# A change to a kernel

A Trainium2 kernel in Tile. Each change is traced through the code before it is run; then its result is given, and at the end why.

## The inputs

From the reference program:

~~~python
D_MODEL = 1024
BATCH = 1
SEQ = 1024
DEPTH = 1
N_HEADS = 8
QK_NOPE_DIM = 64
QK_ROPE_DIM = 32
V_HEAD_DIM = 64
Q_LORA_RANK = 384
KV_LORA_RANK = 256
ROPE_BASE = 10000.0
Q_BLOCK = 128
QK_DIM = QK_NOPE_DIM + QK_ROPE_DIM
ATTN_WIDTH = N_HEADS * V_HEAD_DIM
CONV_CHANNELS = 512
CONV_KERNEL = 31
N_GROUPS = 4
EXPERTS_PER_GROUP = 8
TOP_K_IN_GROUP = 2
D_EXPERT = 128
EPS = 1e-6
SPLIT_POINTS = tuple(int(v) for v in np.cumsum([Q_LORA_RANK, KV_LORA_RANK, QK_ROPE_DIM, 2 * CONV_CHANNELS]))
IN_COLS = Q_LORA_RANK + KV_LORA_RANK + QK_ROPE_DIM + 2 * CONV_CHANNELS + 2 * D_MODEL
kernel_name = "hybrid_mla_conformer_hmoe_adaln"
_drawn_inputs = setup_inputs
def setup_inputs(seed: int = 0) -> dict:
    key = jax.random.key(seed)
    ks = iter(jax.random.split(key, 32))
    L, D = DEPTH, D_MODEL
    def nrm(shape, scale):
        return jax.random.normal(next(ks), shape, jnp.float32) * scale
    x = nrm((BATCH, SEQ, D), 1.0)
    c = nrm((BATCH, D), 1.0)
    offsets = jax.random.randint(next(ks), (BATCH, 1), 0, 1024, dtype=jnp.int32)
    positions = offsets + jnp.arange(SEQ, dtype=jnp.int32)[None, :]
    G, E, F = N_GROUPS, EXPERTS_PER_GROUP, D_EXPERT
    return {
        "x": x, "c": c, "positions": positions,
        "ada_w": nrm((L, D, 6 * D), 0.5 * D ** -0.5),
        "ada_b": nrm((L, 6 * D), 0.02),
        "norm1_g": 1.0 + nrm((L, D), 0.02),
        "norm2_g": 1.0 + nrm((L, D), 0.02),
        "w_in": nrm((L, D, IN_COLS), D ** -0.5),
        "q_norm_g": 1.0 + nrm((L, Q_LORA_RANK), 0.02),
        "w_uq": nrm((L, Q_LORA_RANK, N_HEADS * QK_DIM), Q_LORA_RANK ** -0.5),
        "kv_norm_g": 1.0 + nrm((L, KV_LORA_RANK), 0.02),
        "w_ukv": nrm((L, KV_LORA_RANK, N_HEADS * (QK_NOPE_DIM + V_HEAD_DIM)), KV_LORA_RANK ** -0.5),
        "w_o_attn": nrm((L, ATTN_WIDTH, D), ATTN_WIDTH ** -0.5),
        "conv_w": nrm((L, CONV_KERNEL, CONV_CHANNELS), CONV_KERNEL ** -0.5),
        "conv_b": nrm((L, CONV_CHANNELS), 0.02),
        "conv_ln_g": 1.0 + nrm((L, CONV_CHANNELS), 0.02),
        "conv_ln_b": nrm((L, CONV_CHANNELS), 0.02),
        "w_conv_out": nrm((L, CONV_CHANNELS, D), CONV_CHANNELS ** -0.5),
        "w_out": nrm((L, D, D), D ** -0.5),
        "router_group_w": nrm((L, D, G), D ** -0.5),
        "router_group_b": nrm((L, G), 0.01),
        "router_expert_w": nrm((L, D, G * E), D ** -0.5),
        "router_expert_b": nrm((L, G * E), 0.01),
        "expert_w_gate": nrm((L, G, E, D, F), D ** -0.5),
        "expert_w_up": nrm((L, G, E, D, F), D ** -0.5),
        "expert_w_down": nrm((L, G, E, F, D), F ** -0.5),
        "final_norm_g": 1.0 + nrm((D,), 0.02),
    }
def setup_inputs(seed=0):
    import zlib
    import numpy as np
    out = dict(_drawn_inputs(seed))
    spreads = {}
    factors = {'ada_b': 3.121,
     'norm1_g': 8.0,
     'norm2_g': 5.187,
     'q_norm_g': 8.0,
     'w_uq': 2.967,
     'kv_norm_g': 8.0,
     'conv_b': 8.0,
     'conv_ln_g': 8.0,
     'conv_ln_b': 8.0,
     'router_group_b': 8.0,
     'router_expert_b': 8.0,
     'final_norm_g': 2.799}
    for name, (base, spread) in spreads.items():
        noise = np.random.default_rng([zlib.crc32(name.encode()), seed]).standard_normal(out[name].shape)
        drawn = base * np.exp(spread * noise) if base else spread * noise
        out[name] = __import__('jax').numpy.asarray(drawn.astype(out[name].dtype))
    for name, factor in factors.items():
        out[name] = (out[name] * factor).astype(out[name].dtype)
    return out
~~~

## The kernel

This version passes the check below. Parts that the changes do not touch are left out, as marked.

~~~python
import math
from contextlib import ExitStack
from fractions import Fraction
import numpy as np
import concourse.bass as bass
import concourse.tile as tile
from concourse import mybir
from concourse.bass import ds
from concourse.masks import make_identity
from concourse._compat import with_exitstack
F32 = mybir.dt.float32
F32R = mybir.dt.float32r
BF16 = mybir.dt.bfloat16
I32 = mybir.dt.int32
U32 = mybir.dt.uint32
AF = mybir.ActivationFunctionType
OP = mybir.AluOpType
AX = mybir.AxisListType
PSUM = bass.MemoryType.PSUM
DRAM = bass.MemoryType.DRAM
P = 128
T = 1024
D = 1024
NT = T // P
KD = D // P
H = 8
DN = 64
DR = 32
DQ = DN + DR
DV = 64
QL = 384
KL = 256
CC = 512
CK = 31
NG = 4
NE = 8
E = NG * NE
F = 128
EPS = 1e-6
ROPE_BASE = 10000.0
SCALE = DQ ** -0.5
NEG = -1.0e30
PAD = 1048576.0
@with_exitstack
def hybrid_layer(ctx: ExitStack, tc: tile.TileContext, x, c, positions, ada_w, ada_b, norm1_g,
# ... lines 46 to 50 left out
    V, A, G, PE, SY = nc.vector, nc.scalar, nc.gpsimd, nc.tensor, nc.sync
# ... lines 52 to 56 left out
    out2 = out[0]
    def open_pool(name, side=None, space=None, bufs=1):
        kw = dict(name=name, bufs=bufs, reuse_waits="tile")
        if side:
            kw["side"] = side
        if space is not None:
            kw["space"] = space
        st = ExitStack()
        return st.enter_context(tc.tile_pool(**kw)), st
# ... lines 66 to 70 left out
    def bank(name, tag, bufs):
        return psum.tile([P, 512], F32, name=name, tag=tag, bufs=bufs)
    def ps_mm(name):
        return bank(name, "mm", 4)
    def ps_tr(name):
        return bank(name, "tr", 2)
    def ps_o(name):
        return bank(name, "o", 2)
    adascr = dram.tile([32, P], F32, name="adascr")
    gscr = dram.tile([16, P, T], F32, name="gscr")
    mscr = dram.tile([KD, P, T], F32, name="mscr")
    lscr = dram.tile([T, QL + KL + DR], F32, name="lscr")
    xscr = dram.tile([T, D], F32, name="xscr")
    yscr = dram.tile([T, D], F32, name="yscr")
    def f32(ap):
        return ap.bitcast(F32)
    def mm3(ps, lh, ll, rh, rl, first, last):
        PE.matmul(ps, lh, rh, start=first, stop=False)
        PE.matmul(ps, lh, rl, start=False, stop=False)
        PE.matmul(ps, ll, rh, start=False, stop=last)
    def rsqrt_steps(dst, h, scale, eps):
# ... lines 92 to 94 left out
        V.tensor_single_scalar(di, h.bitcast(I32), 1, op=OP.arith_shift_right)
# ... lines 96 to 98 left out
        for _ in range(3):
            tmp = consts.tile([P, w], F32, name="nwt", tag=f"nwt{w}", bufs=2)
# ... lines 101 to 109 left out
    def run(steps):
        for _ in steps:
            pass
    def rsqrt(dst, h, scale, eps):
        run(rsqrt_steps(dst, h, scale, eps))
    def interleave(*streams):
        streams = [iter(a) for a in streams]
        while streams:
            streams = [a for a in streams if next(a, StopIteration) is not StopIteration]
    ident = consts.tile([P, P], F32, name="ident")
    make_identity(nc, ident)
    pro, pro_s = open_pool("pro", "right")
    iota_i = pro.tile([P, P], I32, name="iota_i", tag="md", bufs=2)
    G.iota(iota_i, pattern=[[1, P]], base=0, channel_multiplier=0)
    iota_f = consts.tile([P, P], F32, name="iota_f")
    V.tensor_copy(iota_f, iota_i)
    pidx_i = consts.tile([P, 1], I32, name="pidx_i")
    G.iota(pidx_i, pattern=[[0, 1]], base=0, channel_multiplier=1)
    pidx = consts.tile([P, 1], F32, name="pidx")
    V.tensor_copy(pidx, pidx_i)
    tri = consts.tile([P, P], BF16, name="tri")
    V.tensor_scalar(tri, iota_f, pidx, None, op0=OP.is_gt)
    ones_b = consts.tile([P, P], BF16, name="ones_b")
    V.memset(ones_b, 1.0)
    ones_c = consts.tile([P, 1], F32, name="ones_c")
    V.memset(ones_c, 1.0)
    cnt4 = consts.tile([P, NG], F32, name="cnt4")
    V.tensor_scalar(cnt4, iota_f[:, :NG], -1.0, float(NG), op0=OP.mult, op1=OP.add)
    cnt8 = consts.tile([P, NE], F32, name="cnt8")
    V.tensor_scalar(cnt8, iota_f[:, :NE], -1.0, float(NE), op0=OP.mult, op1=OP.add)
    R_N1, R_AB, R_N2, R_QG, R_KG, R_CB, R_LG, R_LB, NR = 0, 8, 56, 64, 67, 69, 73, 77, 81
    c_sb = pro.tile([P, KD], F32, name="c_sb")
    rows = pro.tile([P, P], F32, name="rows")
    for r0, ap, n in ((R_N1, norm1_g[0], 8), (R_AB, ada_b[0], 48), (R_N2, norm2_g[0], 8),
                      (R_QG, q_norm_g[0], 3), (R_KG, kv_norm_g[0], 2), (R_CB, conv_b[0], 4),
                      (R_LG, conv_ln_g[0], 4), (R_LB, conv_ln_b[0], 4)):
        G.dma_start(rows[r0:r0 + n, :], ap.rearrange("(k p) -> k p", p=P))
    cwr = pro.tile([CK, CC], F32, name="cwr")
    G.dma_start(cwr, conv_w[0])
    pos_i = pro.tile([P, NT], I32, name="pos_i")
    G.dma_start(pos_i, positions[0].rearrange("(t p) -> p t", p=P))
    cols = consts.tile([P, NR], F32, name="cols")
    cw = consts.tile([P, 4, CK], F32, name="cw")
    def column_vectors():
        pt = ps_tr("pcols")
        PE.transpose(pt[:, :NR], rows[:NR, :], ident[:NR, :NR])
        V.tensor_copy(cols, pt[:, :NR])
    def conv_columns():
        pt = ps_tr("pcw")
        for j in range(4):
            PE.transpose(pt[:, j * CK:(j + 1) * CK], cwr[:, j * P:(j + 1) * P], ident[:CK, :CK])
        A.activation(cw.rearrange("p a b -> p (a b)"), pt[:, :4 * CK], AF.Copy, scale=0.5)
    NF = DR // 2
    cosT = consts.tile([P, NT, NF], F32, name="cosT", tag="cosT")
    sinT = consts.tile([P, NT, NF], F32, name="sinT", tag="sinT")
    TWO_PI = Fraction("6.28318530717958647692528676655900576839433879875021164194988918461563")
    def pieces(x, bits, n):
        out_ = []
        for _ in range(n):
            v = Fraction(2) ** (math.floor(math.log2(x)) + 1 - bits)
            v *= x // v
            out_.append(float(v))
            x -= v
        return out_
    def rotary():
        W = NT * NF
        pos_f = pro.tile([P, NT], F32, name="pos_f")
        V.tensor_copy(pos_f, pos_i)
        invf = pro.tile([P, NF], F32, name="invf")
# ... lines 179 to 183 left out
        MAGIC = 12582912.0
        def nearest(dst, src, unit, scale=None):
            if scale is None:
                V.tensor_scalar(dst, src, MAGIC * unit, None, op0=OP.add)
            else:
                V.tensor_scalar(dst, src, scale, MAGIC * unit, op0=OP.mult, op1=OP.add)
            V.tensor_scalar(dst, dst, MAGIC * unit, None, op0=OP.subtract)
# ... lines 191 to 204 left out
        def wrap():
            nearest(r, a, 1.0, 1.0 / (2.0 * math.pi))
            for v in parts:
                V.scalar_tensor_tensor(a, r, -v, a, op0=OP.mult, op1=OP.add)
        wrap()
        nearest(r, tt, 1.0)
        V.tensor_tensor(tt, tt, r, op=OP.subtract)
# ... lines 212 to 218 left out
    cact = consts.tile([P, KD], F32, name="cact")
    def silu_c():
        cs_t = pro.tile([P, KD], F32, name="cs_t")
        A.activation(cs_t, c_sb, AF.Tanh, scale=0.5)
        V.scalar_tensor_tensor(cact, cs_t, 1.0, c_sb, op0=OP.add, op1=OP.mult)
        V.tensor_scalar_mul(cact, cact, 0.5)
    mdiag = consts.tile([P, NT, P], BF16, name="mdiag")
    vflag = consts.tile([1, 1], I32, name="vflag")
    phi = consts.tile([P, NT], F32, name="phi")
    plo = consts.tile([P, NT], F32, name="plo")
    def int_halves(hi, lo, src, tmp):
        V.tensor_single_scalar(tmp, src, 16, op=OP.arith_shift_right)
        V.tensor_copy(hi, tmp)
        V.tensor_single_scalar(tmp, src, 65535, op=OP.bitwise_and)
        V.tensor_copy(lo, tmp)
    def later_than(dst, bhi, blo, i, tmp):
        V.tensor_scalar(tmp, bhi, phi[:, i:i + 1], 65536.0, op0=OP.subtract, op1=OP.mult)
        V.scalar_tensor_tensor(tmp, blo, plo[:, i:i + 1], tmp, op0=OP.subtract, op1=OP.add)
        V.tensor_scalar(dst, tmp, 0.0, NEG, op0=OP.is_gt, op1=OP.mult)
    pos_row = bass.AP(tensor=positions.tensor, offset=positions.offset, ap=[[0, P], [1, T]])
    def masks(pool, tag, bufs):
        it = pro.tile([P, NT], I32, name="pos_t")
        int_halves(phi, plo, pos_i, it)
        pb = pool.tile([P, T], I32, name="posb", tag=tag, bufs=bufs)
        SY.dma_start(pb, pos_row)
        pr = pro.tile([1, 2, NT], F32, name="pos_r")
# ... lines 245 to 247 left out
        pd = pro.tile([1, NT], F32, name="pos_d")
        V.tensor_tensor(pd[:, :NT - 1], pr[:, 1, 1:], pr[:, 0, :NT - 1], op=OP.is_le)
        V.tensor_reduce(vflag, pd[:, :NT - 1], axis=AX.X, op=OP.max)
        bhi = pool.tile([P, T], F32, name="posbh", tag=tag, bufs=bufs)
        blo = pool.tile([P, T], F32, name="posbl", tag=tag, bufs=bufs)
        bt = pool.tile([P, T], I32, name="posbt", tag=tag, bufs=bufs)
        int_halves(bhi, blo, pb, bt)
        for i in range(NT):
            sl = slice(i * P, (i + 1) * P)
            tmp = pro.tile([P, P], F32, name=f"md{i}", tag="md", bufs=2)
            later_than(mdiag[:, i], bhi[:, sl], blo[:, sl], i, tmp)
    hpool, hpool_s = open_pool("hpool", "left")
    hT = [[hpool.tile([P, KD, 512], F32R, name=f"hT{n}{s}") for s in "hl"] for n in range(2)]
# ... lines 261 to 263 left out
    ada = consts.tile([P, 48], F32, name="ada")
    s1 = consts.tile([P, KD], F32, name="s1")
    ms = consts.tile([P, NT], F32, name="ms")
    rstd = consts.tile([P, NT], F32, name="rstd")
    xn = {}
    def buf4(shape, name, dt=F32):
        return sb.tile(shape, dt, name=name, tag="xt", bufs=4)
    def buf3(shape, name):
        return sb.tile(shape, F32, name=name, tag="b4", bufs=3)
    xts = {}
    def x_load(t):
        xts[t] = buf4([P, D], f"x{t}")
        SY.dma_start(xts[t], x2[t * P:(t + 1) * P, :])
    def x_square(t):
        n, i = divmod(t, 4)
        A.activation(hT[n][1][:, 2 * i:2 * i + 2].rearrange("p a b -> p (a b)"), xts[t], AF.Square,
                     accum_out=ms[:, t:t + 1])
    def x_scales(t0, t1):
        for t in range(t0, t1):
            V.tensor_scalar_mul(xts[t], xts[t], rstd[:, t:t + 1])
            yield
    def x_norm(t0, t1):
        yield from rsqrt_steps(rstd[:, t0:t1], ms[:, t0:t1], 1.0 / D, EPS)
        yield
        yield from x_scales(t0, t1)
    def x_trans(n, k):
        p = ps_tr(f"xT{n}{k}")
        for i in range(4):
            PE.transpose(p[:, i * P:(i + 1) * P], xts[4 * n + i][:, k * P:(k + 1) * P], ident)
        xn[n, k] = sb.tile([P, 512], F32, name=f"xn{n}{k}", tag="xn", bufs=8)
        return p
    def x_trans2(k, t):
        p = ps_tr(f"xT{k}{t}")
        for i in range(4):
            kk, tt = k + i // 2, t + i % 2
            PE.transpose(p[:, i * P:(i + 1) * P], xts[tt][:, kk * P:(kk + 1) * P], ident)
        for i in range(2):
            if t == 0:
                xn[0, k + i] = sb.tile([P, 512], F32, name=f"xn0{k + i}", tag="xn", bufs=8)
            A.copy(xn[0, k + i][:, t * P:(t + 2) * P], p[:, i * 2 * P:(i + 1) * 2 * P])
    adaw = ada_w[0].rearrange("(p k) (b n) -> p k b n", k=KD, b=6)
    adaw_ = {}
    def ada_load(j):
        if j % 3 == 2:
            adaw_[j] = [buf3([P, 4, 2, P], f"ad{j}{q}") for q in range(2)]
        else:
            adaw_[j] = [cvp.tile([P, 4, 2, P], F32, name=f"ad{j}{q}", tag="ca", bufs=4) for q in range(2)]
        for q in range(2):
            for b in range(2):
                SY.dma_start(adaw_[j][q][:, :, b], adaw[:, 4 * q:4 * q + 4, b, j * P:(j + 1) * P])
    ada_acc = {}
    KS, AK = 7, ()
    def ada_accs(j):
        if j not in ada_acc:
            ada_acc[j] = [pool.tile([P, 2, P], F32, name=f"ac{j}{i}", tag=tag, bufs=2)
                          for i, (pool, tag) in enumerate(((sb, "ac"), (sa, "th")))]
        return ada_acc[j]
    def ada_steps(j, k0, k1):
        acc = ada_accs(j)[0]
        for k in range(k0, k1):
            w, c1 = adaw_[j][k // 4][:, k % 4], cact[:, k:k + 1]
            if k == k0:
                V.tensor_scalar(acc, w, c1, 0.0, op0=OP.mult, op1=OP.add)
            else:
                V.scalar_tensor_tensor(acc, w, c1, acc, op0=OP.mult, op1=OP.add)
            yield
    def ada_pool(j):
        acc = ada_accs(j)[1]
        for k in range(KS, KD):
            w, c1 = adaw_[j][k // 4][:, k % 4], cact[:, k:k + 1]
            to = acc if k == KS else w
            if k in AK:
                A.activation(to, w, AF.Copy, scale=c1)
            else:
                G.tensor_scalar(to, w, c1, 0.0, op0=OP.mult, op1=OP.add)
            if k > KS:
                G.tensor_tensor(acc, acc, w, op=OP.add)
    def ada_products(j):
        yield from ada_steps(j, 0, KS)
        V.tensor_tensor(ada_acc[j][0], ada_acc[j][0], ada_acc[j][1], op=OP.add)
    ada_ps = {}
    def ada_sum(j):
        ada_ps[j] = ps_o(f"pf{j}")
        for b in range(2):
            PE.matmul(ada_ps[j][:, b:b + 1], ada_acc[j][0][:, b], ones_c, start=True, stop=True)
    def first_half(j):
        yield
        p = ada_ps[j]
        av = ada.rearrange("p (b k) -> p b k", k=KD)
        V.tensor_tensor(av[:, 0:2, j], p[:, 0:2],
                        cols[:, R_AB:R_AB + 16].rearrange("p (b k) -> p b k", k=KD)[:, :, j], op=OP.add)
        yield
        V.scalar_tensor_tensor(s1[:, j:j + 1], ada[:, 8 + j:9 + j], 1.0, cols[:, R_N1 + j:R_N1 + j + 1],
                               op0=OP.add, op1=OP.mult)
        yield
        V.tensor_scalar(xn[0, j], xn[0, j], s1[:, j:j + 1], ada[:, j:j + 1], op0=OP.mult, op1=OP.add)
    def ada_block(b):
        acc = sb.tile([P, D], F32, name=f"acc{b}", tag="acc", bufs=1)
        for k in range(KD):
            w = sb.tile([P, D], F32, name=f"aw{b}{k}", tag="aw", bufs=4)
# ... lines 364 to 373 left out
    def lo_part(lo, full, hi):
        G.tensor_tensor(lo, full, f32(hi), op=OP.subtract)
    def h_lo(n, k):
        lo_part(hT[n][1][:, k], xn[n, k], hT[n][0][:, k])
    def w_split(w, hi, lo):
        A.copy(hi, w)
        lo_part(lo, w, hi)
    def wtile(name, src, split=True):
        w = sa.tile([P, KD, P], F32, name=name, tag="raw", bufs=3)
        SY.dma_start(w, src.rearrange("(k p) n -> p k n", p=P))
        hi = sa.tile([P, KD, P], F32R, name=name + "h", tag="wh", bufs=4)
        lo = sa.tile([P, KD, P], F32R, name=name + "l", tag="wl", bufs=4)
        if split:
            w_split(w, hi, lo)
            return hi, lo
        return w, hi, lo
    def w_cols(name, col, split=True):
        return wtile(name, w_in2[:, col:col + P], split)
    def proj_k(p, w, n, k):
        mm3(p, w[0][:, k], w[1][:, k], hT[n][0][:, k], hT[n][1][:, k], k == 0, k == KD - 1)
    def proj(w, n, name):
        p = ps_mm(name)
        for k in range(KD):
            proj_k(p, w, n, k)
        return p
    C0 = QL + KL + DR
    UW = T + CK - 1
    u, cacc = [], []
    for j in range(4):
        ut = cvp.tile([P, UW], F32, name=f"u{j}", tag="cu", bufs=4)
        G.memset(ut[:, :CK - 1], 0.0)
        u.append(ut)
    def glu(j, n, pa, pb):
        th = sa.tile([P, 512], F32, name=f"th{j}{n}", tag="th", bufs=2)
        A.activation(th, pb, AF.Tanh, scale=0.5)
        V.scalar_tensor_tensor(u[j][:, CK - 1 + n * 512:CK - 1 + (n + 1) * 512], th, 1.0, pa,
                               op0=OP.add, op1=OP.mult)
    def conv_w2(j, split=True):
        return w_cols(f"wa{j}", C0 + j * P, split), w_cols(f"wb{j}", C0 + CC + j * P, split)
    order_s = ExitStack()
    order_s.enter_context(tc.manual_schedule(engines={mybir.EngineType.SP}))
# ... lines 415 to 443 left out
    def first_products(n, k):
        for i in range(2):
            proj_k(pp0[n][i], cvw[0][i], n, k)
    def second_half(k):
        p = x_trans(1, k)
        A.activation(xn[1, k], p, AF.Identity, scale=s1[:, k:k + 1], bias=ada[:, k:k + 1])
        A.copy(hT[1][0][:, k], xn[1, k])
        h_lo(1, k)
    halves = {4: (0,), 5: (1, 2), 6: (3, 4), 7: (5, 6), 8: (7,)}
    squares = {2: (4, 5), 3: (6, 7)}
    POOL = {1: (1,), 2: (2,), 3: (3, 4), 4: (5,), 5: (6,), 6: (7,)}
# ... lines 455 to 497 left out
    def conv_taps(j, k0, k1):
        if k0 == 0:
            cacc.append(cvp.tile([P, UW], F32, name=f"cacc{j}", tag="ca", bufs=4))
        a = cacc[j][:, :T]
        for k in range(k0, k1):
            if k == 0:
                V.tensor_scalar(a, u[j][:, :T], cw[:, j, 0:1], cols[:, R_CB + j:R_CB + j + 1],
                                op0=OP.mult, op1=OP.add)
            else:
                V.scalar_tensor_tensor(a, u[j][:, k:k + T], cw[:, j, k:k + 1], a,
                                       op0=OP.mult, op1=OP.add)
# ... lines 509 to 511 left out
    NL = QL + KL + DR
    sl, sl_s = open_pool("sl", "right")
    wl = []
    for k in range(KD):
        w = sa.tile([P, NL], F32, name=f"wl{k}", tag="raw", bufs=3)
        SY.dma_start(w, w_in2[k * P:(k + 1) * P, :NL])
        hi = sl.tile([P, NL], F32R, name=f"wlh{k}")
        lo = sl.tile([P, NL], F32R, name=f"wll{k}")
        A.copy(hi, w)
        G.tensor_tensor(lo, w, f32(hi), op=OP.subtract)
        wl.append((hi, lo))
    for t in range(NT):
        n, i = divmod(t, 4)
        z = sa.tile([P, NL], F32, name=f"z{t}", tag="th", bufs=2)
# ... lines 526 to 534 left out
    s2row = consts.tile([P, 32], F32, name="s2row")
    def ada_rest():
        V.tensor_copy(s2row[:, 0:16], ada[:, 16:32])
        V.scalar_tensor_tensor(s2row[:, 16:24], ada[:, 32:40], 1.0, cols[:, R_N2:R_N2 + 8],
                               op0=OP.add, op1=OP.mult)
        V.tensor_copy(s2row[:, 24:32], ada[:, 40:48])
        p = ps_o("pada")
        PE.transpose(p[:32, :P], s2row, ident)
        r = sb.tile([32, P], F32, name="adar", tag="lt", bufs=4)
        V.tensor_copy(r, p[:32, :P])
        SY.dma_start(adascr, r)
    bst = consts.tile([P, NT, 6], F32, name="bst")
    mv = consts.tile([P, NT, 2], F32, name="mv")
    vv = consts.tile([P, NT], F32, name="vv")
    cs = []
    def conv_stats():
        tokn = [sb.tile([P, CC], F32, name=f"tokn{t}", tag="xn", bufs=8) for t in range(NT)]
# ... lines 552 to 563 left out
        for j in range(4):
            ch = cvp.tile([P, T], F32R, name=f"csh{j}", tag="cu", bufs=4)
            cl = cvp.tile([P, T], F32R, name=f"csl{j}", tag="ca", bufs=4)
            cs.append((ch, cl))
        return tokn
    def conv_act(n, tokn):
        for j in range(4):
# ... lines 571 to 574 left out
            xg = sb.tile([P, 512], F32, name=f"xg{j}{n}", tag="lt", bufs=4)
            V.tensor_scalar(xg, p, cols[:, R_LG + j:R_LG + j + 1], cols[:, R_LB + j:R_LB + j + 1],
                            op0=OP.mult, op1=OP.add)
            th = sb.tile([P, 512], F32, name=f"ct{j}{n}", tag="lt", bufs=4)
# ... lines 579 to 583 left out
    for m in range(16):
        w = w_cols(f"wg{m}", C0 + 2 * CC + m * P)
        for n in range(2):
            p = proj(w, n, f"pg{m}{n}")
            gt = sa.tile([P, 512], F32, name=f"gt{m}{n}", tag="gt", bufs=2)
# ... lines 589 to 603 left out
    sp, sp_s = open_pool("sp", "left")
    ctx.enter_context(sp_s)
    slot_of = {}
    def slot(name, i, shape, dt=F32):
        pool, n_ = slot_of[i]
        return pool.tile(shape, dt, name=name, tag=n_, bufs=1)
    def add_slots(letter, pool, n_):
        for i in range(n_):
            slot_of[f"{letter}{i}"] = (pool, f"{letter}{i}")
    add_slots("S", sp, 18)
    lp, lp_s = open_pool("lp", "left")
    latT = [[lp.tile([P, 5, 512], F32R, name=f"lat{n}{s}") for s in "hl"] for n in range(2)]
    def rope(eng, dst, src, cosb, sinb, tmp):
        a, b = tmp[:, 0], tmp[:, 1]
        for s in range(2):
            eng.tensor_tensor(a[:, s], src[:, s * NF:(s + 1) * NF], cosb, op=OP.mult)
            eng.tensor_tensor(b[:, s], src[:, s * NF:(s + 1) * NF], sinb, op=OP.mult)
        eng.tensor_tensor(dst[:, :NF], a[:, 0], b[:, 1], op=OP.subtract)
        eng.tensor_tensor(dst[:, NF:], a[:, 1], b[:, 0], op=OP.add)
    def lat_small(tg, pool):
        return [pool.tile([P, NT, w], F32, name=f"{tg}{nm}") for nm, w in (("kpe", DR), ("lss", 2), ("lrs", 2))]
    def load_lat(tg, pool, small, alloc, bank_, latT, halves):
        kpe, lss, lrs = small
        for n in halves:
# ... lines 628 to 639 left out
            for i in range(4):
                t = 4 * n + i
                w = ln[i]
                rt = pool.tile([P, 2, 2, NF], F32, name=f"{tg}rt{t}", tag="rt", bufs=2)
# ... lines 644 to 652 left out
    def conv_out(m):
        w = sc.tile([P, 4, P], F32, name=f"wc{m}", tag="raw", bufs=3)
        SY.dma_start(w, w_conv_out[0][:, m * P:(m + 1) * P].rearrange("(k p) n -> p k n", p=P))
        wh = sc.tile([P, 4, P], F32R, name=f"wch{m}", tag="wh", bufs=3)
        wlo = sc.tile([P, 4, P], F32R, name=f"wcl{m}", tag="wl", bufs=3)
        A.copy(wh, w)
        G.tensor_tensor(wlo, w, f32(wh), op=OP.subtract)
        for n in range(2):
            sl_ = slice(n * 512, (n + 1) * 512)
            g = sc.tile([P, 512], F32, name=f"gc{m}{n}", tag="gt", bufs=3)
# ... lines 663 to 670 left out
    for n in range(2):
        conv_out(n)
        load_lat("m", lp, lsm, lambda nm: lnp.tile([P, NL], F32, name=nm, tag="ln", bufs=4), ps_tr, latT, (n,))
    gneg = consts.tile([P, 3], F32, name="gneg")
    V.tensor_scalar_mul(gneg, cols[:, R_QG:R_QG + 3], -1.0)
    wq = []
    for k in range(3):
        w = lnp.tile([P, H // 2, 2, DQ], F32, name=f"wuq{k}", tag="raw", bufs=1)
# ... lines 679 to 681 left out
        tmp = lnp.tile([P, H // 2, 2, P], F32, name=f"wqt{k}", tag="wt", bufs=1)
        g, gm = cols[:, R_QG + k:R_QG + k + 1], gneg[:, k:k + 1]
        HF = DR // 2
# ... lines 685 to 693 left out
        G.tensor_tensor(lo, flat, f32(hi), op=OP.subtract)
# ... lines 695 to 698 left out
    for k in range(2):
        w = lnp.tile([P, H, DN + DV], F32, name=f"wukv{k}", tag="wt", bufs=1)
# ... lines 701 to 706 left out
    for n in range(2):
        tok3 = lnp.tile([P, 4, 3 * DN], F32, name=f"tok3{n}", tag="raw", bufs=1)
# ... lines 709 to 725 left out
    HB = 512
    mpad = aw.tile([P, NT, HB], BF16, name="mpad")
    V.memset(mpad, 0.0)
    V.tensor_copy(mpad[:, :, HB - P:], mdiag)
    zer = aw.tile([P, HB], BF16, name="zer")
    V.memset(zer, 0.0)
    def pe_rows(par):
        return slice(DN, P) if par == 0 else slice(0, DN)
    def fill_kpe(tg, kpe, tmp, tiles):
        V.tensor_copy(tmp.rearrange("p t (r d) -> p t r d", d=DR),
                      kpe[:, :, None, :].to_broadcast([P, NT, P // DR, DR]))
        for n in range(2):
            p = bank(f"{tg}kp{n}", "up", 2)
            for i in range(4):
                PE.transpose(p[:, i * P:(i + 1) * P], tmp[:, 4 * n + i], ident)
            c = slice(n * 512, (n + 1) * 512)
            for par, hi, lo in tiles:
                r = pe_rows(par)
                A.copy(hi[r, c], p[r])
                V.tensor_tensor(lo[r, c], p[r], f32(hi[r, c]), op=OP.subtract)
    def proj_keys(tg, pr, n, latT, pair):
        p = bank(f"{tg}uk{pr}{n}", "up", 2)
        for k in range(2):
            w = [wk[s][:, k, 2 * pr:2 * pr + 2].rearrange("p h e -> p (h e)") for s in range(2)]
            mm3(p, w[0], w[1], latT[n][0][:, 3 + k], latT[n][1][:, 3 + k], k == 0, k == 1)
        c = slice(n * 512, (n + 1) * 512)
        for par in range(2):
            r = slice(par * DN, (par + 1) * DN)
            hi, lo = pair[par]
            A.copy(hi[r, c], p[r])
            V.tensor_tensor(lo[r, c], p[r], f32(hi[r, c]), op=OP.subtract)
    def proj_query(tg, h, n, latT, q, v):
        p = bank(f"{tg}uq{h}{n}", "up", 2)
        for k in range(3):
            mm3(p, wq[k][0][:, h], wq[k][1][:, h], latT[n][0][:, k], latT[n][1][:, k], k == 0, k == 2)
        c = slice(n * 512, (n + 1) * 512)
        V.tensor_tensor(v[:, c], p, tabs[h % 2][:, c], op=OP.mult)
        A.copy(q[0][:, c], v[:, c])
        G.tensor_tensor(q[1][:, c], v[:, c], f32(q[0][:, c]), op=OP.subtract)
    def attend(tg, h, i, q, kT, nb, s, pT, mask, pov, rsum):
        L = nb * P
        bounds = [0, L] if L <= HB else [0, min(HB, L - 2 * P), L]
        m = consts.tile([P, 2], F32, name=f"{tg}m{h}{i}", tag="mx", bufs=4)
# ... lines 769 to 787 left out
    def finish_head(h, pov, rsum):
        V.reciprocal(rsum, rsum)
        for i in range(4):
            V.tensor_tensor(attp[i][:, :, h, :], pov[:, 2 * i:2 * i + 2, :],
                            rsum[:, 2 * i:2 * i + 2, None].to_broadcast([P, 2, DV]), op=OP.mult)
    def head_acc(tg, h):
        po = bank(f"{tg}o{h}", "o", 1)
        rsum = consts.tile([P, NT], F32, name=f"{tg}rs{h}", tag="rs", bufs=2)
        return po.rearrange("p (t d) -> p t d", d=DV), rsum
    def big(name, tag, bufs, dt=F32):
        return aw.tile([P, T], dt, name=name, tag=tag, bufs=bufs)
    kbuf = [[[aw.tile([P, T], F32R, name=f"kb{b}{par}{s}") for s in "hl"] for par in range(2)] for b in range(2)]
# ... lines 800 to 802 left out
    def next_query(h, n):
        if n == 0:
            qb[h] = [aw.tile([P, T], F32R, name=f"q{s}{h}", tag="q" + s, bufs=2) for s in "hl"]
            qb[h].append(big(f"qv{h}", "pt", 3))
        proj_query("m", h, n, latT, qb[h][:2], qb[h][2])
# ... lines 808 to 846 left out
        G.tensor_tensor(lo, w, f32(hi), op=OP.subtract)
        wov_.append((hi, lo))
    vreg = nc.values_load(vflag[0:1, 0:1], min_val=0, max_val=1)
    with tc.If(vreg > 0):
        fb, fb_s = open_pool("fb", "right")
        def fbig(name, tag, bufs=1, dt=F32):
            return fb.tile([P, T], dt, name="f" + name, tag=tag, bufs=bufs)
        flat_ = [[fb.tile([P, 5, 512], F32R, name=f"flat{n}{s}") for s in "hl"] for n in range(2)]
        fsm = lat_small("f", fb)
        load_lat("f", fb, fsm, lambda nm: fb.tile([P, NL], F32, name=nm, tag="k", bufs=4),
# ... lines 857 to 861 left out
        fk = [[fb.tile([P, T], F32R, name=f"fk{par}{s}", tag="k", bufs=4) for s in "hl"] for par in range(2)]
        fill_kpe("f", fsm[0], fbig("kp4", "s").rearrange("p (t c) -> p t c", c=P), [(par, *fk[par]) for par in range(2)])
        for h in range(H):
# ... lines 865 to 867 left out
            fq = [fb.tile([P, T], F32R, name=f"fq{s}{h}", tag="q" + s, bufs=1) for s in "hl"]
# ... lines 869 to 881 left out
    xp, xp_s = open_pool("xp", "right")
# ... lines 883 to 887 left out
    for n in range(2):
        for cc in range(4):
# ... lines 890 to 896 left out
            V.tensor_tensor(at[:, 1], p, f32(at[:, 0]), op=OP.subtract)
    def bc_row(name, sl_, r):
        t_ = slot(name, sl_, [P, D])
        a = adascr[8 * r:8 * r + 8, :]
        SY.dma_start(t_, bass.AP(tensor=a.tensor, offset=a.offset, ap=[[0, P], [1, D]]))
        return t_
    NR_ = 8 + E
    GP = 8
    rw = xp.tile([P, KD, NR_], F32, name="rw")
    rws = xp.tile([P, KD, NR_], F32, name="rws")
# ... lines 907 to 910 left out
    rb = xp.tile([P, NR_], F32, name="rb")
# ... lines 912 to 923 left out
    def split_wout(k, s_hi, s_lo):
        raw = slot(f"wor{k}", f"S{4 + k % 2}", [P, D])
        SY.dma_start(raw, w_out[0][k * P:(k + 1) * P, :])
        (V if k % 2 else G).tensor_tensor(raw, raw, gt1b, op=OP.mult)
        hi, lo = slot(f"woh{k}", s_hi, [P, D], F32R), slot(f"wol{k}", s_lo, [P, D], F32R)
        A.copy(hi, raw)
        V.tensor_tensor(lo, raw, f32(hi), op=OP.subtract)
        wov.append((hi, lo))
# ... lines 932 to 955 left out
    h2c = xp.tile([P, 2, KD], F32, name="h2c")
    for i in range(2):
        SY.dma_start(h2c[:, i], adascr[8 * (2 - i):8 * (2 - i) + 8, :].rearrange("a (b k) -> (a b) k", k=KD))
    ranks = xp.tile([P, NT, 2], F32, name="ranks")
    ohs = xp.tile([P, NT, 2, E], F32, name="ohs")
    vals = xp.tile([P, NT, 2, 3], F32, name="vals")
    cum = xp.tile([P, E], BF16, name="cum")
# ... lines 963 to 967 left out
    def sm(name, shape, dt=F32):
        return xp.tile([P] + shape, dt, name=name, tag=name, bufs=2)
    cns, route_end = {}, [None, None]
    def route(t, p, rst):
        lg = sm("lg", [NR_])
        V.scalar_tensor_tensor(lg, p, rst, rb, op0=OP.mult, op1=OP.add)
# ... lines 974 to 998 left out
        V.tensor_scalar_mul(ngm, g8[:, 0:1], -1.0)
        A.activation(eg4, lg[:, :NG], AF.Exp, bias=ngm, accum_out=zg)
        route_end[0] = A.activation(p2, e8[:, 0:1], AF.Exp, scale=-1.0, bias=e8[:, 1:2]).ins
        V.scalar_tensor_tensor(w1, p2, 1.0, zg, op0=OP.add, op1=OP.mult)
        V.reciprocal(w1, w1)
        V.tensor_tensor(w2, p2, w1, op=OP.mult)
    def ranks_of(t):
        prk = bank(f"rk{t}", "lg", 1)
        PE.matmul(prk[:, :E], tri, cns[t], start=True, stop=False)
        PE.matmul(prk[:, :E], ones_b, cum, start=False, stop=True)
        V.tensor_tensor(cum, cum, cns[t], op=OP.add)
        for s in range(2):
            jk = sm(f"jk{s}", [E])
            V.scalar_tensor_tensor(jk, ohs[:, t, s], 1.0, prk[:, :E], op0=OP.mult, op1=OP.mult,
                                   accum_out=ranks[:, t, s:s + 1])
    def table_step(pt_, t, iot):
        am = sm("am", [2, P])
        V.tensor_tensor(am, iot[:, None, :].to_broadcast([P, 2, P]),
                        ranks[:, t, :, None].to_broadcast([P, 2, P]), op=OP.is_equal)
        bv = sm("bv", [2, 3, E])
        V.tensor_tensor(bv, ohs[:, t, :, None, :].to_broadcast([P, 2, 3, E]),
                        vals[:, t, :, :, None].to_broadcast([P, 2, 3, E]), op=OP.mult)
        for s in range(2):
            PE.matmul(pt_, am[:, s], bv[:, s].rearrange("p a e -> p (a e)"), start=(t == 0 and s == 0),
                      stop=(t == NT - 1 and s == 1))
    seq = ([f"W{i}" for i in (4, 5, 6, 7, 8, 3, 1, 2)] + [f"R{i}" for i in range(8, 16)]
           + ["R16", "R17", "S10", "R18", "R19", "S11", "S6", "S7", "S12", "S8", "S9", "S13",
              "R0", "R1", "S14", "S15"])
    NS, LEAD = len(seq), 2
    for j in range(NS, 3 * E):
        seq.append(seq[(j - NS) * (3 * E - LEAD - 1) // (3 * E - NS - 1)])
    raws = {}
    def load_expert(nm, places, wg_ap, wu_ap, wd_ap, after=()):
        r = [slot(f"r{q}{nm}", places[j], [P, D]) for j, q in enumerate("gud")]
        for j, a in enumerate(after):
            if a is not None:
                V.tensor_copy(r[j][0:1, 0:1], a[0:1, 0:1])
        SY.dma_start(r[0].rearrange("p (k f) -> p k f", k=KD), wg_ap)
        SY.dma_start(r[1].rearrange("p (k f) -> p k f", k=KD), wu_ap)
        SY.dma_start(r[2], wd_ap)
        return r
    def load_e(e, after=None):
        raws[e] = load_expert(str(e), seq[3 * e:], eg[e].rearrange("(p k) f -> p k f", k=KD),
                              eu[e].rearrange("(p k) f -> p k f", k=KD), ed[e],
                              [after if 3 * e + j < NS else None for j in range(3)])
    ms2 = xp.tile([P, NT, 2], F32, name="ms2")
    rst2 = xp.tile([P, NT], F32, name="rst2")
    def out_mm(ps, t, k, n):
        n_, i_ = divmod(t, 4)
        yh, yl = (yT[k, n_][s][:, i_ * P:(i_ + 1) * P] for s in range(2))
        sl_ = slice(n * 512, (n + 1) * 512)
        mm3(ps, yh, yl, wov[k][0][:, sl_], wov[k][1][:, sl_], k == 0, k == KD - 1)
    x1s, x1T, pss, lgs = {}, {}, {}, {}
    def x1_load(t):
        x1s[t] = slot(f"x1_{t}", f"S{(t + 1) % 3}", [P, D])
        SY.dma_start(x1s[t], x2[t * P:(t + 1) * P, :])
    def add_half(t, n):
        sl_ = slice(n * 512, (n + 1) * 512)
        V.tensor_tensor(x1s[t][:, sl_], x1s[t][:, sl_], pss[t, n], op=OP.add)
        if n:
            rows_ = slice(t * P, (t + 1) * P)
            SY.dma_start(xscr[rows_, :], x1s[t])
            SY.dma_start(yscr[rows_, :], x1s[t])
    def trans_half(t, n):
        sl_ = slice(n * 512, (n + 1) * 512)
        if n == 0:
            x1T[t] = slot(f"x1T{t}", ("S5", "W0")[t % 2], [P, D])
        p = bank(f"x1p{t}{n}", "tr", 2)
        for i in range(4):
            k = 4 * n + i
            PE.transpose(p[:, i * P:(i + 1) * P], x1s[t][:, k * P:(k + 1) * P], ident)
        A.copy(x1T[t][:, sl_], p)
        junk = slot(f"junk{t}{n}", "S4", [P, 512])
        A.activation(junk, x1s[t][:, sl_], AF.Square, accum_out=ms2[:, t, n:n + 1])
    def scale_tile(t):
        V.tensor_tensor(ms2[:, t, 0:1], ms2[:, t, 0:1], ms2[:, t, 1:2], op=OP.add)
        c1 = slice(t, t + 1)
        rsqrt(rst2[:, c1], ms2[:, t, 0:1], 1.0 / D, EPS)
        for s in range(2):
            A.copy(vals[:, t, s, 2:3], rst2[:, c1])
    def logits_half(t, n):
        if n == 0:
            lgs[t] = bank(f"lgp{t}", *(("lg", 1) if t < NT - 1 else ("mm", 4)))
        for k in range(4 * n, 4 * n + 4):
            PE.matmul(lgs[t][:, :NR_], x1T[t][:, k * P:(k + 1) * P], rws[:, k], start=(k == 0), stop=(k == KD - 1))
    order = [(t, n, k) for t in range(NT - 2) for n in range(2) for k in range(KD)]
    KH, KM = 2, 4
    MAN = {mybir.EngineType.PE}
# ... lines 1087 to 1091 left out
    for rel, n, f in ((0, 0, lambda t: add_half(t, 0)), (2, 0, lambda t: trans_half(t, 0)),
# ... lines 1093 to 1097 left out
        for t in range(NT):
            events.setdefault(order.index((t, n, KD - 1)) + 1 + rel, []).append((f, t))
    EARLY = 10
    LOADS = {20: range(0, 2), 50: range(2, 5), 80: range(5, EARLY)}
    x1_load(0)
    with tc.manual_schedule(engines=MAN):
        for i in range(max(events) + 1):
            for f, t in events.get(i, ()):
                f(t)
            for e in LOADS.get(i, ()):
                load_e(e)
            if i < len(order):
                t, n, k = order[i]
                if (t, n) not in pss:
                    pss[t, n] = bank(f"po{t}{n}", "mm", 4)
                    if n == 0 and t + 1 < NT:
                        x1_load(t + 1)
                out_mm(pss[t, n], t, k, n)
    def indices(pt_, name):
        t0 = xp.tile([P, E], F32, name="t0" + name)
        V.tensor_scalar(t0, pt_[:, :E], 0.0, PAD, op0=OP.is_equal, op1=OP.mult)
        srcf = xp.tile([P, E], F32, name="sf" + name)
        V.tensor_scalar(srcf, pt_[:, :E], -1.0, None, op0=OP.add)
        src = xp.tile([P, E], I32, name="si" + name)
        V.scalar_tensor_tensor(src, pt_[:, :E], -1.0, t0, op0=OP.add, op1=OP.add)
        wv = xp.tile([P, 2 * E], F32, name="wv" + name)
        V.tensor_scalar_mul(wv[:, :E], pt_[:, E:2 * E], 0.5)
        route_end[1] = V.tensor_copy(wv[:, E:], pt_[:, 2 * E:]).ins
        return src, srcf, wv
    src, srcf, wv = indices(tab[:, :3 * E], "")
    pc = bank("pcnt", "lg", 1)
    PE.matmul(pc[:, :E], ones_b, cum, start=True, stop=True)
    cmax = xp.tile([P, 1], F32, name="cmax")
    V.tensor_reduce(cmax, pc[:, :E], axis=AX.X, op=OP.max)
    counts = xp.tile([P, E], F32, name="counts")
    V.tensor_copy(counts, pc[:, :E])
    nbk = xp.tile([P, 1], I32, name="nbk")
    V.tensor_scalar(nbk, cmax, float(P - 1), None, op0=OP.add)
    V.tensor_single_scalar(nbk, nbk, 7, op=OP.arith_shift_right)
    psum_s.close()
    psum, psum_s = open_pool("psum4", space=PSUM)
    xgs = [slot(f"xg{i}", f"S{i}", [P, D]) for i in (0, 4, 1, 2)]
    NX = len(xgs)
    gathers = []
    for w in xgs[:NX - 1]:
        G.memset(w, 0.0)
    cnt = [0]
    hids = [consts.tile([P, P], F32, name=f"hid{i}", tag=t) for i, t in enumerate(("cosT", "sinT"))]
    hdr = slot("hdr", "S16", [P, 2, 2, P], F32R)
    def expert(nm, xb, raw, src, wcol, rcol, keep=None):
        i_ = cnt[0]
        cnt[0] += 1
        if i_ == NX - 1:
            with tc.issue_after(gathers[-1]):
                G.memset(xb, 0.0)
        g_ = G.indirect_dma_start(out=xb, out_offset=None, in_=xscr,
                             in_offset=bass.IndirectOffsetOnAxis(ap=src, axis=0),
                             bounds_check=T - 1, oob_is_err=False)
        gathers.append(g_.ins)
        yield
        rg, ru, rd = raw()
        rdh, rdl = (slot(f"rd{s}{nm}", f"R{2 + 2 * (i_ % 2) + j}", [P, D], F32R) for j, s in enumerate("hl"))
        if i_ < 2:
            with tc.issue_after(route_end[0]):
                A.copy(rdh, rd)
            with tc.issue_after(route_end[1]):
                V.tensor_tensor(rdl, rd, f32(rdh), op=OP.subtract)
        else:
            A.copy(rdh, rd)
            V.tensor_tensor(rdl, rd, f32(rdh), op=OP.subtract)
        A.activation(xb, xb, AF.Copy, scale=rcol)
        xT = slot(f"xT{nm}", ("S5", "W0")[i_ % 2], [P, D])
        xv = xb.rearrange("t (p k) -> t k p", k=KD)
        for q in range(2):
            p = bank(f"xp{nm}{q}", "tr", 2)
            for i in range(4):
                k = 4 * q + i
                c, ks = slice(i * P, (i + 1) * P), slice(k * P, (k + 1) * P)
                PE.transpose(p[:, c], xv[:, k, :], ident)
            for i in range(4):
                k = 4 * q + i
# ... lines 1179 to 1186 left out
        for o, w in ((0, rg), (P, ru)):
            for k in range(KD):
                ks = slice(k * P, (k + 1) * P)
                PE.matmul(pa[:, o:o + P], w[:, ks], xT[:, ks], start=(k == 0), stop=(k == KD - 1))
        hid = hids[i_ % 2]
        hdh, hdl = (hdr[:, i_ % 2, j] for j in range(2))
        A.activation(hid, pa[:, :P], AF.Tanh, scale=0.5)
        V.scalar_tensor_tensor(hid, hid, 1.0, pa[:, :P], op0=OP.add, op1=OP.mult)
        V.tensor_tensor(hid, hid, pa[:, P:2 * P], op=OP.mult)
        A.copy(hdh, hid)
        V.tensor_tensor(hdl, hid, f32(hdh), op=OP.subtract)
        yield
        ob = slot(f"ob{nm}", ("R6", "R7", "S17")[i_ % 3], [P, D])
        for n in range(2):
            sl_ = slice(n * 512, (n + 1) * 512)
            p = bank(f"pd{nm}{n}", "pd", 4)
            mm3(p, hdh, hdl, rdh[:, sl_], rdl[:, sl_], True, True)
            V.scalar_tensor_tensor(ob[:, sl_], p, wcol, gt2b[:, sl_], op0=OP.mult, op1=OP.mult)
            if keep:
                A.copy(keep[0][:, sl_], ob[:, sl_])
                V.tensor_tensor(keep[1][:, sl_], ob[:, sl_], f32(keep[0][:, sl_]), op=OP.subtract)
        if keep:
            return
        G.indirect_dma_start(out=yscr, out_offset=bass.IndirectOffsetOnAxis(ap=src, axis=0),
                             in_=ob, in_offset=None, bounds_check=T - 1, oob_is_err=False,
                             compute_op=OP.add)
    last = {}
    for j, w in enumerate(seq[:3 * E]):
        last[w] = j
    free = iter(sorted(last, key=last.get))
    r0 = [(f"r0{t}", next(free)) for t in range(NT)]
    KEEP = 2
    kept = {}
    def keep_slots(e):
        kept[e] = [slot(f"{nm}{e}", next(free), [P, D], F32R) for nm in ("kh", "kl", "km")]
        at = xp.tile([P, NT], F32, name=f"at{e}", tag="at", bufs=1)
        V.tensor_scalar(at, iota_f[:, :NT], -float(P), srcf[:, e:e + 1], op0=OP.mult, op1=OP.add)
        V.tensor_tensor(kept[e][2].rearrange("p (t q) -> p t q", q=P), iota_f[:, None, :].to_broadcast([P, NT, P]),
                        at[:, :, None].to_broadcast([P, NT, P]), op=OP.is_equal)
    AHEAD = (0, 2, 3, 4)
    runs = {}
    for i in range(E + AHEAD[-1]):
        if i < E:
            if i >= E - KEEP:
                keep_slots(i)
            runs[i] = expert(str(i), xgs[i % NX], lambda e=i: raws[e], src[:, i:i + 1].bitcast(U32),
                             wv[:, i:i + 1], wv[:, E + i:E + i + 1], kept.get(i))
        for a in AHEAD:
            if 0 <= i - a < E:
                next(runs[i - a], None)
        if i == 1:
            for e in range(EARLY, E):
                load_e(e, xgs[1])
    gfin = slot("gfin", next(free), [P, D])
    SY.dma_start(gfin, bass.AP(tensor=final_norm_g.tensor, offset=final_norm_g.offset, ap=[[0, P], [1, D]]))
    ms3 = xp.tile([P, NT], F32, name="ms3")
    rst3 = xp.tile([P, NT], F32, name="rst3")
    r0 = [slot(*a, [P, D]) for a in r0]
    r1 = [slot(f"r1{t}", next(free), [P, D]) for t in range(NT)]
    def rows_of(t):
        return slice(t * P, (t + 1) * P)
    def sum_square(t):
        A.activation(r1[t], r0[t], AF.Square, accum_out=ms3[:, t:t + 1])
    def finish(t0, t1):
        rsqrt(rst3[:, t0:t1], ms3[:, t0:t1], 1.0 / D, EPS)
        for t in range(t0, t1):
            if t in (1, 4):
                A.activation(r1[t], r0[t], AF.Copy, scale=rst3[:, t:t + 1])
                G.tensor_tensor(r1[t], r1[t], gfin, op=OP.mult)
            else:
                V.scalar_tensor_tensor(r1[t], r0[t], rst3[:, t:t + 1], gfin, op0=OP.mult, op1=OP.mult)
            SY.dma_start(out2[rows_of(t), :], r1[t])
    for t in range(NT):
        for n in range(2):
            p = bank(f"pk{t}{n}", "pd", 4)
            sl_ = slice(n * 512, (n + 1) * 512)
            for e, (kh, kl, km) in kept.items():
                for w in (kh, kl):
                    PE.matmul(p, km[:, rows_of(t)], w[:, sl_], start=(e == E - KEEP and w is kh),
                              stop=(e == E - 1 and w is kl))
            if n:
                V.tensor_copy(r0[t][:, sl_], p)
            else:
                A.copy(r0[t][:, sl_], p)
    BATCHES = ((0, 2), (2, 5), (5, 8))
    for t0, t1 in BATCHES:
        for t in range(t0, t1):
            G.dma_start(r0[t], yscr[rows_of(t), :], accum_op=OP.add)
            sum_square(t)
        finish(t0, t1)
    nblk = nc.values_load(nbk[0:1, 0:1], min_val=1, max_val=NT)
    iot = xp.tile([P, P], F32, name="iot")
    V.tensor_copy(iot, iota_f)
    erank = xp.tile([P, E], F32, name="erank")
    V.tensor_scalar(erank, iota_f[:, :E], -1.0, float(E), op0=OP.mult, op1=OP.add)
    NL_ = 2 * T // (P + 1)
    with tc.For_i(1, nblk, 1):
        for t in range(NT):
            SY.dma_start(yscr[rows_of(t), :], r0[t])
        V.tensor_scalar(iot, iot, float(P), None, op0=OP.add)
        pt_ = bank("tabx", "tr", 2)
        for t in range(NT):
            table_step(pt_[:, :3 * E], t, iot)
        sx, _, wx = indices(pt_[:, :3 * E], "x")
        key = xp.tile([P, E], F32, name="key")
        V.scalar_tensor_tensor(key, counts, iot[:, 0:1], erank, op0=OP.is_gt, op1=OP.mult)
        top = xp.tile([P, 16], F32, name="top")
# ... lines 1294 to 1296 left out
        todo = xp.tile([P, 16], I32, name="todo")
        V.tensor_scalar(todo, top, -1.0, float(E), op0=OP.mult, op1=OP.add)
        n_x = xp.tile([P, 1], F32, name="n_x")
        n_i = xp.tile([P, 1], I32, name="n_i")
        V.tensor_scalar(top, top, 0.0, None, op0=OP.is_gt)
        V.tensor_reduce(n_x, top, axis=AX.X, op=OP.add)
        V.tensor_copy(n_i, n_x)
        nx = nc.values_load(n_i[0:1, 0:1], min_val=0, max_val=NL_)
        with tc.For_i(0, nx, 1) as iv:
            e1 = xp.tile([P, 1], I32, name="e1")
            V.tensor_copy(e1, todo[:, ds(iv, 1)])
            ev = nc.values_load(e1[0:1, 0:1], min_val=0, max_val=E - 1)
            sc1 = xp.tile([P, 1], I32, name="sc1")
            wc1 = xp.tile([P, 2], F32, name="wc1")
# ... lines 1311 to 1313 left out
            r = load_expert("x", ("S4", "S1", "S2"), eg[ds(ev, 1)].rearrange("o (p k) f -> p (o k) f", k=KD),
                            eu[ds(ev, 1)].rearrange("o (p k) f -> p (o k) f", k=KD),
                            ed[ds(ev, 1)].rearrange("o f d -> f (o d)"))
            run(expert("x", xgs[0], lambda: r, sc1.bitcast(U32), wc1[:, 0:1], wc1[:, 1:2]))
        for t in range(NT):
            SY.dma_start(r0[t], yscr[rows_of(t), :])
            sum_square(t)
        finish(0, NT)
    psum_s.close()
_INS = ['x', 'c', 'positions', 'ada_w', 'ada_b', 'norm1_g', 'norm2_g', 'w_in', 'q_norm_g', 'w_uq',
# ... lines 1324 to 1326 left out
_OUTS = [((1, 1024, 1024), 'float32')]
def kernel(**inputs):
    import numpy as _np
    import concourse.bacc as _bacc
    import concourse.tile as _tile
    from concourse import mybir as _mybir
    from concourse.bass_utils import run_bass_kernel_spmd as _run
    nc = _bacc.Bacc("TRN2", target_bir_lowering=False, num_devices=1)
    arrays, args = {}, []
    for name in _INS:
        a = _np.ascontiguousarray(inputs[name])
        arrays[f"in_{name}_dram"] = a
        args.append(nc.dram_tensor(f"in_{name}_dram", a.shape, _mybir.dt.from_np(a.dtype), kind="ExternalInput").ap())
    for i, (shape, dtype) in enumerate(_OUTS):
        dt = _mybir.dt.from_np(_np.dtype(dtype))
        args.append(nc.dram_tensor(f"out_{i}_dram", shape, dt, kind="ExternalOutput").ap())
    with _tile.TileContext(nc, schedule_with_timeline_sim=True) as tc:
        hybrid_layer(tc, *args)
    r = _run(nc, [arrays], core_ids=[0])
    got = tuple(r.results[0][f"out_{i}_dram"] for i in range(len(_OUTS)))
    return got[0]
~~~

## The check

Each version is built for the chip and then run in the instruction-level simulator with its race detector on. The run must end, and the outputs must be finite and agree with the reference within bounds. A version can fail by a data race, a semaphore race, a deadlock, NaN or inf, wrong values, a read of memory that it has not written, or a refusal by the build. The simulator fills memory that was never written with NaN and refuses most reads of bytes that still belong to an earlier tile. Tile gives a tile its slot at its first write; tiles of one tag take their slots in the order in which the code first writes them, while other ready work may be reordered; a deadlock over slots is found when the kernel is built.

## Change 1, to the kernel above

~~~diff
--- before.py
+++ after.py
@@ -1023,10 +1023,10 @@
                       stop=(t == NT - 1 and s == 1))
     seq = ([f"W{i}" for i in (4, 5, 6, 7, 8, 3, 1, 2)] + [f"R{i}" for i in range(8, 16)]
            + ["R16", "R17", "S10", "R18", "R19", "S11", "S6", "S7", "S12", "S8", "S9", "S13",
-              "R0", "R1", "S14", "S15"])
-    NS, LEAD = len(seq), 2
+              "R0", "R1", "S14", "S15", "S2"])
+    NS, LEAD, LAG = len(seq), 3, 4
     for j in range(NS, 3 * E):
-        seq.append(seq[(j - NS) * (3 * E - LEAD - 1) // (3 * E - NS - 1)])
+        seq.append(seq[min((j - NS) * (3 * E - LEAD - 1) // (3 * E - NS - 1), j - LAG)])
     raws = {}
     def load_expert(nm, places, wg_ap, wu_ap, wd_ap, after=()):
         r = [slot(f"r{q}{nm}", places[j], [P, D]) for j, q in enumerate("gud")]
@@ -1136,7 +1136,7 @@
     V.tensor_single_scalar(nbk, nbk, 7, op=OP.arith_shift_right)
     psum_s.close()
     psum, psum_s = open_pool("psum4", space=PSUM)
-    xgs = [slot(f"xg{i}", f"S{i}", [P, D]) for i in (0, 4, 1, 2)]
+    xgs = [slot(f"xg{i}", f"S{i}", [P, D]) for i in (0, 4, 1)]
     NX = len(xgs)
     gathers = []
     for w in xgs[:NX - 1]:
@@ -1223,7 +1223,7 @@
         V.tensor_scalar(at, iota_f[:, :NT], -float(P), srcf[:, e:e + 1], op0=OP.mult, op1=OP.add)
         V.tensor_tensor(kept[e][2].rearrange("p (t q) -> p t q", q=P), iota_f[:, None, :].to_broadcast([P, NT, P]),
                         at[:, :, None].to_broadcast([P, NT, P]), op=OP.is_equal)
-    AHEAD = (0, 2, 3, 4)
+    AHEAD = (0, 1, 2, 3)
     runs = {}
     for i in range(E + AHEAD[-1]):
         if i < E:
~~~

### Trace

1. The hunks, in order.
   - Hunk 1: `seq` gains `"S2"`, so its literal length goes from 32 to 33. `LEAD` becomes 3, and a cap `j - LAG` with `LAG = 4` is added. This touches the places of `raws`, the `3 * e + j < NS` test in `load_e`, and the derived `last`, `free`, `r0`, `r1`, `kept` and `gfin`.
   - Hunk 2: `xgs` loses tag S2, leaving S0, S4, S1. `NX` becomes 3.
   - Hunk 3: `AHEAD` goes from (0, 2, 3, 4) to (0, 1, 2, 3).

2. Length of `seq`: 8 W + 8 R, then 12, then R0, R1, S14, S15, S2 gives 33. For j >= 33 the source is min((j-33)*92//62, j-4).
   - j=33 gives 0, j=34 gives 1, j=35 gives 2, j=36 gives 4.
   - j=55 gives 2024//62 = 32.
   - j=93 gives 89, j=94 gives 90, and j=95 gives min(92, 91) = 91.

   Is a source taken twice? The first term rises by 1 or 2 per step, and the cap bites only at 95, moving 90 to 91. Sources are strictly increasing, and the shortest reuse distance is 4. The old formula gave 93 for j=95, a distance of 2, so the tail is looser than before. No fault in the chain itself.

3. S2 before the experts: `x1s[t]` takes `S{(t+1)%3}`, so t=1, 4, 7 use S2. Then j=32 is the down weight of expert 10. `load_e(10, xgs[1])` tests 32 < 33 and writes r[2][0:1,0:1] from `xgs[1]`, then the DMA covers all of r[2]. At i=1, `next(runs[1])` has issued the gather into `xgs[1]`, and that tile was memset, so the source is written. The later weight in S2 is j=55, the up weight of expert 18. These are ordered by slot release. Closed.

4. Three gather tiles: `for w in xgs[:NX - 1]` clears S0 and S4. `i_ == NX - 1` clears `xgs[2]` (S1) at expert 2 before its gather. Expert 3 gathers into `xgs[0]`, already initialised. Its reads by expert 0 (`A.activation(xb, ...)` and the transposes) are traced at i=1, ahead of the i=3 gather if they all lie in the second stage. Accesses to one tile get tracked dependencies in either case. Closed on printed lines; part of `expert` is left out.

5. `AHEAD`: at trip I, stage two of expert I-1 is traced before the last stage of I-3. Both have the same parity, so both use the same R2..R5 tags for `rdh`/`rdl`. Previously the pair was I-2 and I-4, the same gap of 2 in the same trace order. The reads of I-3 need only its own `hdh`, `hdl` and `rdh`, none of which comes from I-1, so the slot wait has no printed cycle. The last trip is i = 34, which finishes expert 31. Closed.

6. Who else consumes `seq`? `free` lists the places by last use. A place's last j is one that no later j names as its source. Those are 3, 6, 9, ..., 45 (15 values), then 49, 52, 55, and so on.
   - `r0` takes the first eight: 3 to 24.
   - The two `keep_slots` calls take six: 27 to 42.
   - `gfin` takes 45.
   - `r1` takes 49, 52, 55, ...

   Is 55 really a last use? k=37 gives 3404//62 = 54 and k=38 gives 3496//62 = 56, so nothing reuses 55. By step 2, seq[55] = seq[32] = S2. So `r1[2]` is placed in tag S2, which has `bufs=1`.

7. Is S2 used again while `r1[2]` lives? The inner loop has `load_expert("x", ("S4", "S1", "S2"), ...)`, which puts the down weight `rdx` in S2. `r1[2]` is first written before the outer loop, by `sum_square(2)` in the batches. It is accessed again inside the outer loop, after the inner one: `sum_square(t)` and `finish(0, NT)`. In the old code S2 belonged to `xgs[3]` and was not in `seq`, so `free` could never give it out. S4 and S1 still hold only gather tiles that the loop does not touch.

8. Follow the wait. The first write of `rdx` is `SY.dma_start(r[2], wd_ap)`, which needs tag S2 released.
   - The release of `r1[2]` depends on all its accessors, including the output DMA of `finish(0, NT)` in the loop.
   - That follows `sum_square(2)`, which reads `r0[2]` loaded from `yscr`.
   - That load must follow the scatter-add of `expert("x")` into `yscr`.
   - The scatter reads `ob`, made from `rdh`/`rdl`, which are copied from `rdx`.

   The chain closes on itself, and reordering cannot break data dependencies. The loop body is traced whatever `nblk` is at run time, so the cycle exists at build.

9. Remaining places: the other tags of `expert("x")` and its loads are S0, S4, S1, R2, R3, S17, S16 and S5. None is in `seq`, so S2 is the sole clash. `free` needs 8+6+1+8 = 23 of 33 places, so it does not run out.

10. Weighing: steps 2 to 5 close. The one fault is S2 serving both `r1[2]`, live across the overflow loop, and `rdx` inside it. It does not depend on data or schedule. The forecast is a slot deadlock found when the kernel is built.

Verdict before the run: it deadlocks (chance of passing: 5 in 100).

### Result

The version deadlocked.

~~~text
DeadlockException: Deadlock detected!
Tile rdx_13369 (needed by I-13334, BassTileLoopBlock from kernel.py::1305) is waiting for a slot of tag 'S2' of pool 'sp' (bufs=1); all of that tag's slots are held by r12_13029.
If the tiles on a line above must be live at the same time, raise bufs= for their tag or give some of them another tag.
  line 1343, in kernel: with _tile.TileContext(nc, schedule_with_timeline_sim=True) as tc:
~~~

## Trying a fix

Steps 6 to 8 found this fault. The holder `r12_13029` is `r1[2]`, placed through `seq[55]`, and `rdx_13369` is the overflow loop's down weight. Both want the single S2 slot of pool 'sp'. A repair can keep S2 out of the places `free` hands out, while experts 10 and 18 keep it.

~~~diff
--- before.py
+++ after.py
@@ -1214,5 +1214,5 @@
     for j, w in enumerate(seq[:3 * E]):
         last[w] = j
-    free = iter(sorted(last, key=last.get))
+    free = iter(sorted((w for w in last if w != "S2"), key=last.get))
     r0 = [(f"r0{t}", next(free)) for t in range(NT)]
     KEEP = 2
~~~

`free` now offers 32 places for 23 requests. `r0`, `kept` and `gfin` keep theirs; `r1[2]` moves from last use 55 to 58, and `r1[7]` ends at 73, a weight of expert 24 that is released before. S2 is then free for `rdx` once expert 18 is done. The new risk is a second fault, such as a race from the three gather tiles, hidden until the build completes. The traced orders speak against it. Chance of passing: 88 in 100.

The patched version passed the check.

The run confirms that keeping S2 out of `free` cures the deadlock. The three gather tiles and `AHEAD` passed with it, but no run tested either alone, and the patched version was not run on a chip. No hunk is given up. `r1[2]` to `r1[7]` now take places whose last weights come later in `seq`. Another place to mend is the last tag in `load_expert("x", ("S4", "S1", "S2"), ...)`, with a tag that holds no tile live across the loop; no run tested that.

## Why change 1 failed

The rule, from the code and the message: a new tile in a one-buffer tag waits until the earlier tile is released, and it deadlocks where that release itself waits for the new tile. Before the change the same `load_expert` line was safe, because its third tag held `xgs[3]`. That tag was never in `seq`, so `free` could not hand it out, and its gather tile was finished with before the loop.

On a chip. The build stops while the instructions are being ordered, so no program exists and nothing reaches a chip.

The trace in hindsight. Steps 6 to 8 decided it. Step 2 has one false phrase, "moving 90 to 91": at j = 95 the first term is 62 * 92 // 62 = 92, which the same step prints, and the cap moves 92 to 91. Its conclusion of distinct sources holds. Step 5 lists the needs of the last stage as only `hdh`, `hdl` and `rdh`; the printed `mm3` there reads `rdl` too, which is also the expert's own, so its conclusion is not changed. Steps 4 and 5 rested partly on left-out lines of `expert`. The failing version never ran. The patched version did, with three gather tiles and `AHEAD = (0, 1, 2, 3)`, and its pass agrees with the conclusions of both steps.

To carry over. When a tag is moved into a list from which later code draws places by last use, compute which long-lived tile receives it. Then check every hard-coded use of that tag while that tile is live, also inside loops, for a release that would wait for the new tile.
